# A change to a kernel

A Trainium2 kernel in raw Bass. Each change is traced through the code before it is run; then its result is given, and at the end why.

## The inputs

From the reference program:

~~~python
D_MODEL = 1024
BATCH = 1
SEQ = 2048
DEPTH = 1
EPS = 1e-6
NEG_INF = -1e30
ATTN_HEADS = 8
ATTN_KV_HEADS = 2
ATTN_HEAD_DIM = 64
ATTN_WIDTH = ATTN_HEADS * ATTN_HEAD_DIM
ATTN_KV_WIDTH = ATTN_KV_HEADS * ATTN_HEAD_DIM
WINDOW = 128
BLOCK = 128
NUM_BUCKETS = 32
MAX_DISTANCE = 128
GLA_HEADS = 4
GLA_KEY_DIM = 64
GLA_VALUE_DIM = 128
GLA_KEY_WIDTH = GLA_HEADS * GLA_KEY_DIM
GLA_WIDTH = GLA_HEADS * GLA_VALUE_DIM
GLA_GATE_RANK = 16
GLA_GATE_NORMALIZER = 16.0
GLA_CHUNK = 64
MIX_WIDTH = ATTN_WIDTH + GLA_WIDTH
SPLIT_SIZES = (ATTN_WIDTH, ATTN_KV_WIDTH, ATTN_KV_WIDTH, ATTN_WIDTH,
               GLA_KEY_WIDTH, GLA_KEY_WIDTH, GLA_WIDTH, GLA_WIDTH, GLA_GATE_RANK)
N_IN = sum(SPLIT_SIZES)
kernel_name = "hybrid_swa_sink_gla_parallel_heads"
_drawn_inputs = setup_inputs
def setup_inputs(seed: int = 0) -> dict:
    key = jax.random.key(seed)
    ks = jax.random.split(key, 11)
    nrm = jax.random.normal
    return {
        "x": nrm(ks[0], (BATCH, SEQ, D_MODEL), jnp.float32),
        "norm_gain": 1.0 + 0.01 * nrm(ks[1], (DEPTH, D_MODEL), jnp.float32),
        "w_in": nrm(ks[2], (DEPTH, D_MODEL, N_IN), jnp.float32) * D_MODEL ** -0.5,
        "w_gate_up": nrm(ks[3], (DEPTH, GLA_GATE_RANK, GLA_KEY_WIDTH), jnp.float32) * GLA_GATE_RANK ** -0.5,
        "b_gate": 0.1 * nrm(ks[4], (DEPTH, GLA_KEY_WIDTH), jnp.float32),
        "rel_bias": 0.1 * nrm(ks[5], (NUM_BUCKETS, ATTN_HEADS), jnp.float32),
        "sinks": 0.5 * nrm(ks[6], (DEPTH, ATTN_HEADS), jnp.float32),
        "gla_norm_gain": 1.0 + 0.01 * nrm(ks[7], (DEPTH, GLA_VALUE_DIM), jnp.float32),
        "w_out": nrm(ks[8], (DEPTH, MIX_WIDTH, D_MODEL), jnp.float32) * MIX_WIDTH ** -0.5,
        "final_norm_gain": 1.0 + 0.01 * nrm(ks[9], (D_MODEL,), jnp.float32),
    }
def setup_inputs(seed=0):
    import zlib
    import numpy as np
    out = dict(_drawn_inputs(seed))
    spreads = {}
    factors = {'norm_gain': 6.528,
     'b_gate': 3.321,
     'rel_bias': 8.0,
     'sinks': 8.0,
     'gla_norm_gain': 8.0,
     'final_norm_gain': 5.703}
    for name, (base, spread) in spreads.items():
        noise = np.random.default_rng([zlib.crc32(name.encode()), seed]).standard_normal(out[name].shape)
        drawn = base * np.exp(spread * noise) if base else spread * noise
        out[name] = __import__('jax').numpy.asarray(drawn.astype(out[name].dtype))
    for name, factor in factors.items():
        out[name] = (out[name] * factor).astype(out[name].dtype)
    return out
~~~

## The kernel

This version passes the check below. Parts that the changes do not touch are left out, as marked.

~~~python
from contextlib import ExitStack
import numpy as np
import concourse.bass as bass
from concourse import mybir
F32 = mybir.dt.float32
F32R = mybir.dt.float32r
BF16 = mybir.dt.bfloat16
ALU = mybir.AluOpType
ACT = mybir.ActivationFunctionType
P = 128
D = 1024
S = 2048
T = S // P
KT = D // P
# ... lines 15 to 20 left out
GH, GK, GV, GR, GC = 4, 64, 128, 16, 64
# ... lines 22 to 29 left out
N_IN = C_R + GR
HALF = KT // 2
NW = 512
G_ZA, G_ZG, G_KV, G_Q, G_QK, G_V, G_OUT0, G_OUT1 = range(8)
# ... lines 34 to 51 left out
def a_filled(t, k):
    return 9 * t + (k - 3)
def a_bank(k):
# ... lines 55 to 66 stand in the diff
    if isinstance(t, int) and t == T:
        return 4 * t - 4 + g
    return 4 * t + (g - 2)
def acc_prior(t, g):
    if isinstance(t, int) and t == 0:
        return 0
    if isinstance(t, int) and t == T:
        return 2 * t + (g - 4) // 2
    return 2 * t + (g // 2 - 1)
def is_t(t, n):
    return isinstance(t, int) and t == n
def steps(eng, body):
    body(0, 0)
    body(1, 1)
    with eng.Fori(2, T - 2, 2) as t:
# ... lines 82 to 85 left out
def hybrid_block(nc, x, norm_gain, w_in, w_gate_up, b_gate, rel_bias, sinks, gla_norm_gain, w_out,
                 final_norm_gain, out):
    x_t = x.rearrange("o (t p) d -> (o t) p d", p=P)
    out_t = out.rearrange("o (t p) d -> (o t) p d", p=P)
# ... lines 90 to 95 stand in the diff
            return ctx.enter_context(nc.sbuf_tensor(name, shape, dt))
        def bank(name):
            return ctx.enter_context(nc.psum_tensor(name, [P, 512], F32))
        def sem(name):
            return ctx.enter_context(nc.semaphore(name))
        w_block = [sb(f"w_block{i}", [P, 2, KT, NW], F32R) for i in range(3)]
        xb = sb("xb", [P, 2, D])
        ht = sb("ht", [P, 2, 2, KT, P], F32R)
# ... lines 104 to 106 left out
        stage_r = sb("stage_r", [P, KT, GR])
        ident = sb("ident", [P, P])
# ... lines 109 to 115 left out
        w_r = sb("w_r", [P, KT, 2 * GR], F32R)
        r_t = sb("r_t", [2 * GR + 1, P])
        w_up = sb("w_up", [2 * GR + 1, GKW])
# ... lines 119 to 128 left out
        x_loaded = [sem(f"x_loaded{i}") for i in range(2)]
# ... lines 130 to 145 left out
        ss_ready = sem("ss_ready")
        ms_ready = sem("ms_ready")
# ... lines 148 to 153 stand in the diff
            eng.sem_inc(held, 1)
        def square_x(act, n, slot, loads):
            act.wait_ge(x_loaded[slot], loads)
            nc.scalar.activation(junk[:], xb[:, slot, :], ACT.Square,
                                 accum_out=ss[:, slot:slot + 1]).then_inc(ss_ready, 1)
        def rstd_x(pool, n, slot):
            pool.wait_ge(ss_ready, n + 1)
            hold(pool)
            nc.gpsimd.tensor_scalar(ms[:, slot:slot + 1], ss[:, slot:slot + 1], 1.0 / D, EPS,
                                    ALU.mult, ALU.add).then_inc(ms_ready, 1)
            pool.wait_ge(ms_ready, n + 1)
            nc.gpsimd.tensor_tensor(rstd[:, slot:slot + 1], ms[:, slot:slot + 1], half[:, 0:1],
                                    ALU.pow).then_inc(rstd_ready, 1)
        def scale_x(dve, n, slot):
            dve.wait_ge(rstd_ready, n + 1)
            nc.vector.tensor_scalar(xb[:, slot, :], xb[:, slot, :], rstd[:, slot:slot + 1], None,
                                    ALU.mult).then_inc(h_ready, 1)
        def raw_pair(g, i):
            if g == G_OUT1:
                return raw_out[:, i % 2]
            return raw_w[:, i]
        def load_raw(sp, g, i):
            c0, n = G_COLS[g]
            if g == G_OUT1:
# ... lines 178 to 201 left out
        def split_hi(act, g, kts):
            for kt in kts:
                raw, dst, gain = split_views(g, kt)
                if g >= G_QK and kt == 0:
                    act.wait_ge(acc_filled, 4 * T - (3, 2, 0, 0)[g - G_QK])
                if g == G_OUT1 and kt == 0:
                    act.wait_ge(w_lo, split_count(G_OUT0, KT - 1))
                if g == G_OUT1:
                    act.wait_ge(raw_out_loaded[(kt // 2) % 2], 32 * (kt // 4 + 1))
                else:
                    act.wait_ge(raw_loaded[kt // 2], 32 * (g + 1))
                nc.scalar.activation(dst[:, 0], raw, ACT.Copy, scale=gain).then_inc(w_hi, 1)
        def split_lo(dve, g, kts):
            for kt in kts:
                raw, dst, gain = split_views(g, kt)
                dve.wait_ge(w_hi, split_count(g, kt))
                nc.vector.scalar_tensor_tensor(out=dst[:, 1], in0=raw, scalar=gain, in1=dst[:, 0].bitcast(F32),
                                               op0=ALU.mult, op1=ALU.subtract).then_inc(w_lo, 1)
        def split_r_hi():
            nc.scalar.wait_ge(raw_r_loaded, 16)
            for kt in range(KT):
                nc.scalar.activation(w_r[:, kt, 0:GR], stage_r[:, kt, :], ACT.Copy,
                                     scale=gain_col[:, kt:kt + 1]).then_inc(w_r_hi, 1)
        def split_r_lo():
            for kt in range(KT):
                nc.vector.wait_ge(w_r_hi, kt + 1)
# ... lines 228 to 233 stand in the diff
        oa = bank("oa")
        with ExitStack() as pa:
# ... lines 236 to 252 left out
            acc_filled = sem("acc_filled")
            acc_drained = [sem(f"acc_drained{i}") for i in range(2)]
            tp_filled = sem("tp_filled")
# ... lines 256 to 276 left out
            def a_data(eng, t, k):
                eng.wait_ge(tp_drained[a_bank(k)], a_prior(t, k) + 1)
        with ExitStack() as pb:
# ... lines 280 to 284 left out
            mix_t = sbb("mix_t", [P, 2, KT, P], F32R)
# ... lines 286 to 310 left out
            rb = tp[2]
# ... lines 312 to 317 left out
            b_acc_filled = sem("b_acc_filled")
            b_acc_drained = [sem(f"b_acc_drained{i}") for i in range(2)]
            b_tp_filled = sem("b_tp_filled")
            b_tp_drained = [sem(f"b_tp_drained{i}") for i in range(2)]
            r_filled = sem("r_filled")
            rt_copied = sem("rt_copied")
# ... lines 324 to 344 left out
            mix_hi = sem("mix_hi")
# ... lines 346 to 356 left out
            def b_data(eng, t, k):
                eng.wait_ge(b_tp_drained[k % 2], b_prior(t, k) + 1)
# ... lines 359 to 361 left out
        with nc.Block() as block:
            @block.sync
            def _(sp):
                sp.dma_start(xb[:, 0, :], x_t[0]).then_inc(x_loaded[0], 16)
# ... lines 366 to 369 left out
                sp.dma_start(xb[:, 1, :], x_t[1]).then_inc(x_loaded[1], 16)
# ... lines 371 to 375 left out
                sp.dma_start(w_up[0:GR, :], w_gate_up[0]).then_inc(const_loaded, 16)
                sp.dma_start(w_up[GR:2 * GR, :], w_gate_up[0]).then_inc(const_loaded, 16)
                sp.dma_start(w_up[2 * GR:, :], b_gate).then_inc(const_loaded, 16)
                for g in (G_ZG, G_KV, G_Q):
# ... lines 380 to 388 left out
                sp.wait_ge(tp_filled, 2)
                sp.dma_start(xb[:, 0, :], x_t[2]).then_inc(x_loaded[0], 16)
                sp.dma_start(stage_r[:], w_in_k[:, :, C_R:N_IN]).then_inc(raw_r_loaded, 16)
# ... lines 392 to 397 stand in the diff
                    if not (isinstance(t, int) and t == 0):
# ... lines 399 to 407 stand in the diff
                    step(t, 0, t + 3)
# ... lines 409 to 416 left out
                for i in range(2):
                    load_raw(sp, G_OUT1, i)
# ... lines 419 to 421 left out
                sp.dma_start(yb[:, 0, :], x_t[0]).then_inc(y_loaded[0], 16)
                sp.dma_start(gain_row[:], final_norm_gain.partition_broadcast(P))\
                  .then_inc(gain_loaded_b, 16)
                sp.wait_ge(mixa_stored, 16 * T)
# ... lines 426 to 431 stand in the diff
                        sp.dma_start(out_t[t - 2], yb[:, p, :]).then_inc(out_stored[p], 16)
                    if is_t(t, T):
                        return
                    if not is_t(t, 0):
                        settle(sp)
                        sp.wait_ge(b_tp_filled, b_filled(t, 1))
                        sp.dma_start(mix[:], mix_dram[t]).then_inc(mix_loaded, 16)
                        if not is_t(t, 1):
# ... lines 440 to 457 stand in the diff
                sp.dma_start(out_t[T - 1], yb[:, (T - 1) % 2, :]).then_inc(out_stored[(T - 1) % 2], 16)
# ... lines 459 to 461 left out
            def _(pool):
                nc.gpsimd.memset(half[:], -0.5).then_inc(const_set, 1)
                nc.gpsimd.memset(ident[:], 0.0).then_inc(ident_set, 1)
                pool.wait_ge(ident_set, 1)
                nc.gpsimd.affine_select(out=ident[:], in_=ident[:], compare_op=ALU.not_equal,
                                        fill=1.0, base=0, pattern=[[-1, P]],
                                        channel_multiplier=1).then_inc(ident_set, 1)
                nc.gpsimd.memset(r_t[:], 1.0).then_inc(const_set, 1)
# ... lines 470 to 473 left out
                rstd_x(pool, 0, 0)
# ... lines 475 to 484 left out
                def step(t, p):
                    first = isinstance(t, int) and t == 0
                    tail = isinstance(t, int) and t == T
                    if not tail:
                        rstd_x(pool, t + 1, 1 - p)
# ... lines 490 to 492 left out
                        if not (isinstance(t, int) and t < 2):
# ... lines 494 to 504 left out
                    if not tail:
                        pool.wait_ge(rec_ready, 4 * t + 4)
                        pool.wait_ge(acc_drained[1], 2 * t + 1)
                        if not (isinstance(t, int) and t < 2):
# ... lines 509 to 519 left out
                def step(t, p):
                    if not is_t(t, 0):
                        pool.wait_ge(at_copied, t)
                        hold(pool)
                        nc.gpsimd.affine_select(
                            out=a_t[:], in_=a_t[:], compare_op=ALU.is_ge, fill=0.0, base=0,
# ... lines 526 to 533 stand in the diff
                        nc.gpsimd.tensor_scalar(ms4[:], ss4[:], 1.0 / GV, EPS, ALU.mult, ALU.add)\
                            .then_inc(ms4_ready, 1)
# ... lines 536 to 554 left out
            def _(act):
                nc.scalar.preload_act_table_set("natural_log_exp_and_others")
# ... lines 557 to 562 stand in the diff
                                         ACT.Copy).then_inc(h_hi, 1)
                split_hi(act, G_ZA, range(2))
                for j in range(2):
                    act.wait_ge(tp_filled, j + 1)
                    nc.scalar.activation(ht[:, 0, 0, HALF * j:HALF * j + HALF, :],
                                         tp[j][:, :].rearrange("p (k c) -> p k c", c=P),
                                         ACT.Copy).then_inc(h_hi, 1)
                split_hi(act, G_ZA, range(2, KT))
                split_hi(act, G_ZG, range(KT))
                def step(t, p):
                    first = isinstance(t, int) and t == 0
                    second = isinstance(t, int) and t == 1
                    tail = isinstance(t, int) and t == T
                    cols = P if second else 2 * P
                    if not tail:
                        square_x(act, t + 1, 1 - p, 8 * t + (16 if p == 0 else 24))
                    if not first:
                        act.wait_ge(tp_filled, a_filled(t, 0))
                        nc.scalar.activation(q2t[:, 0:4, :], tp[a_bank(0)][:, :].rearrange(
                            "p (h c) -> p h c", c=P), ACT.Copy).then_inc(tp_drained[a_bank(0)], 1)
                    def exp_z(j):
                        act.wait_ge(acc_filled, 4 * t + (j + 1))
# ... lines 585 to 588 left out
                        nc.scalar.activation(ez[:, 2 + j, :], acc[j][:, :], ACT.Copy)\
# ... lines 590 to 596 left out
                    def probs_t_out(j):
                        act.wait_ge(tp_filled, a_filled(t, 2 + j))
                        b = a_bank(2 + j)
                        src = tp[b][:, :].rearrange("p (h s c) -> p h s c", h=2, s=2)
                        nc.scalar.activation(probs_t[:, 2 * j:2 * j + 2, 0:cols // P, :], src[:, :, 0:cols // P, :],
                                             ACT.Copy).then_inc(tp_drained[b], 1)
                    last = isinstance(t, int) and t == T - 1
                    if not tail:
                        exp_z(0)
                    if first:
                        split_hi(act, G_KV, range(KT))
                    if last:
                        split_hi(act, G_QK, range(2))
                    if tail:
                        split_hi(act, G_V, range(4, 8))
                    if not first:
                        exps(0)
                    if last:
                        split_hi(act, G_QK, range(2, 4))
# ... lines 616 to 622 left out
                    if first:
                        split_hi(act, G_Q, range(KT))
                    if not first:
                        probs_t_out(2)
                    if last:
                        split_hi(act, G_QK, range(4, 8))
                    if not tail:
                        h_part_hi(t, 0, 1 - p)
                        h_part_hi(t, 1, 1 - p)
                        act.wait_ge(tp_filled, a_filled(t, 8))
                        nc.scalar.activation(k2t[:, :, p, :, :], tp[a_bank(8)][:, :].rearrange(
                            "p (s h c) -> p s h c", s=2, h=AKV), ACT.Copy)\
                            .then_inc(tp_drained[a_bank(8)], 1)
                        act.wait_ge(acc_filled, 4 * t + 4)
                        if not first:
                            act.wait_ge(tp_filled, a_filled(t, 1))
                        nc.scalar.activation(q2[:, :, 0:AD], acc[1][:, :].rearrange(
                            "p (h d) -> p h d", d=AD), ACT.Copy, scale=AD ** -0.5).then_inc(q_hi, 1)
                    if is_t(t, T - 2):
                        split_r_hi()
                    if last:
                        split_hi(act, G_V, range(4))
                steps(act, step)
                pass_a_done(act)
                def hi_part(t, k, dst, counter):
                    act.wait_ge(b_tp_filled, b_filled(t, k))
                    nc.scalar.activation(dst, tp[k % 2][:, :].rearrange("p (k c) -> p k c", c=P),
                                         ACT.Copy).then_inc(counter, 1)
                def square_y(t, p):
# ... lines 652 to 671 stand in the diff
                            "p (j c) -> p j c", c=P), ACT.Copy)
# ... lines 673 to 679 stand in the diff
                                             scale=GK ** -0.5)
                        nc.scalar.activation(qk[:, GKW:], acc[0][:, GKW:], ACT.Copy)\
                            .then_inc(b_acc_drained[0], 1)
                        act.wait_ge(r_filled, 2 * t + 2)
                        if not first:
                            act.wait_ge(ls_ready, t)
                        y = rb[:, 256:512]
                        nc.scalar.activation(l_b[:], y, ACT.Abs).then_inc(l_ready, 1)
                        act.wait_ge(l_ready, 3 * t + 1)
# ... lines 689 to 695 stand in the diff
                        nc.scalar.activation(fexp[:], fsum[:], ACT.Exp, scale=1.0 / GATE_NORM)\
                            .then_inc(fexp_ready, 1)
                    if not first:
                        act.wait_ge(o_filled, t)
                        if not is_t(t, 1):
# ... lines 701 to 704 left out
                    if not tail:
# ... lines 706 to 708 left out
                        nc.scalar.activation(e_dn[:], bb, ACT.Exp, scale=-1.0 / GATE_NORM)\
# ... lines 710 to 724 stand in the diff
                square_y(T + 1, 1)
            @block.vector
            def _(dve):
                nc.vector.memset(line, NEG).then_inc(line_set, 1)
                nc.vector.memset(zline, 0.0).then_inc(line_set, 1)
                scale_x(dve, 0, 0)
                dve.wait_ge(ident_set, 2)
                nc.vector.tensor_copy(ident_r[:], ident[:]).then_inc(ident_set, 1)
                split_lo(dve, G_ZA, range(2))
                for j in range(2):
                    dve.wait_ge(h_hi, j + 1)
                    nc.vector.tensor_tensor(ht[:, 0, 1, HALF * j:HALF * j + HALF, :],
                                            tp[j][:, :].rearrange("p (k c) -> p k c", c=P),
                                            ht[:, 0, 0, HALF * j:HALF * j + HALF, :].bitcast(F32),
                                            ALU.subtract).then_inc(tp_drained[j], 1)
                split_lo(dve, G_ZA, range(2, KT))
                split_lo(dve, G_ZG, range(KT))
                def step(t, p):
                    first = isinstance(t, int) and t == 0
                    second = isinstance(t, int) and t == 1
                    tail = isinstance(t, int) and t == T
# ... lines 746 to 761 left out
                    def recip(j, c):
                        dve.wait_ge(e1_ready, 2 * t + (j + 1))
                        nc.vector.reciprocal(ez[:, j, 256 * c:256 * c + 256],
                                             ez[:, j, 256 * c:256 * c + 256]).then_inc(rec_ready, 1)
                    def probs_t_out(j):
                        dve.wait_ge(tp_filled, a_filled(t, 2 + j))
                        b = a_bank(2 + j)
                        src = tp[b][:, :].rearrange("p (h s c) -> p h s c", h=2, s=2)
                        nc.vector.tensor_copy(probs_t[:, 2 * j:2 * j + 2, 0:cols // P, :],
                                              src[:, :, 0:cols // P, :]).then_inc(tp_drained[b], 1)
                    if not tail:
                        scale_x(dve, t + 1, 1 - p)
                    last_tile = isinstance(t, int) and t == T - 1
                    if first:
                        split_lo(dve, G_KV, range(KT))
                        split_lo(dve, G_Q, range(KT))
                    if not first:
                        dve.wait_ge(tp_filled, a_filled(t, 1))
                        nc.vector.tensor_copy(q2t[:, 4:8, :], tp[a_bank(1)][:, :].rearrange(
                            "p (h c) -> p h c", c=P)).then_inc(tp_drained[a_bank(1)], 1)
                        if tail:
                            split_lo(dve, G_V, range(4, 6))
# ... lines 784 to 786 left out
                    if last_tile:
                        split_lo(dve, G_QK, range(2))
                    if tail:
                        split_lo(dve, G_V, range(6, 8))
                    if not (first or tail):
                        recip(0, 0)
# ... lines 793 to 796 left out
                    if last_tile:
                        split_lo(dve, G_QK, range(2, 4))
                    if not (first or tail):
                        recip(0, 1)
# ... lines 801 to 808 left out
                    if last_tile:
                        split_lo(dve, G_QK, range(4, 8))
                    if not tail:
                        if not first:
                            recip(1, 0)
                        dve.wait_ge(acc_filled, 4 * t + 3)
                        if not first:
                            dve.wait_ge(tp_filled, a_filled(t, 0))
# ... lines 817 to 835 left out
                    if not tail:
                        for k in range(2):
                            dve.wait_ge(h_hi, 2 * t + (3 + k))
                            nc.vector.tensor_tensor(
                                ht[:, 1 - p, 1, HALF * k:HALF * k + HALF, :],
                                tp[a_bank(6 + k)][:, :].rearrange("p (k c) -> p k c", c=P),
                                ht[:, 1 - p, 0, HALF * k:HALF * k + HALF, :].bitcast(F32),
                                ALU.subtract).then_inc(tp_drained[a_bank(6 + k)], 1)
# ... lines 844 to 857 stand in the diff
                        split_lo(dve, G_V, range(4))
# ... lines 859 to 861 left out
                def lo_part(t, k, dst, hi, counter, count):
                    dve.wait_ge(counter, count)
                    nc.vector.tensor_tensor(dst, tp[k % 2][:, :].rearrange("p (k c) -> p k c", c=P),
                                            hi.bitcast(F32), ALU.subtract).then_inc(b_tp_drained[k % 2], 1)
                def finish(t, p):
                    if is_t(t, 2):
                        dve.wait_ge(gain_loaded_b, 16)
                    dve.wait_ge(rsy_ready, t - 1)
                    nc.vector.scalar_tensor_tensor(out=yb[:, p, :], in0=yb[:, p, :], scalar=rsy[:, p:p + 1],
                                                   in1=gain_row[:], op0=ALU.mult, op1=ALU.mult)\
# ... lines 872 to 879 stand in the diff
                        dve.wait_ge(u_filled, t)
                        dve.wait_ge(state_ready, 2 * t)
# ... lines 882 to 889 stand in the diff
                                                       in1=l_b[:], op0=ALU.min, op1=ALU.subtract)\
# ... lines 891 to 901 left out
                            .then_inc(fsum_ready, 1)
# ... lines 903 to 910 stand in the diff
                        if not first:
                            dve.wait_ge(x_state, t)
# ... lines 913 to 918 stand in the diff
                            last = nc.vector.tensor_tensor(mix_g[:, o], o_b[o], mix_g[:, o], ALU.mult)
                        last.then_inc(mix_ready, 1)
                        lo_part(t, 1, mix_t[:, 1, HALF:KT, :], mix_t[:, 0, HALF:KT, :], mix_hi, 2 * t)
                    if not tail:
                        dve.wait_ge(decay_ready, t + 1)
                        dve.wait_ge(b_tp_filled, b_filled(t, 2))
                        nc.vector.tensor_tensor(q_dec[:], tp[0][:, 0:2 * P].rearrange(
# ... lines 926 to 936 stand in the diff
                        for g in range(2):
                            dve.wait_ge(b_acc_filled, acc_use(t, 2 + g) + 1)
# ... lines 939 to 946 left out
            def _(pe):
                def h_transposes(t, k, slot, xslot):
                    b = a_bank(6 + k)
                    for c in range(4):
                        kt = HALF * k + c
                        last = nc.tensor.transpose(tp[b][:, c * P:(c + 1) * P],
                                                   xb[:, xslot, kt * P:(kt + 1) * P], ident[:])
                    last.then_inc(tp_filled, 1)
                def project_b(b, g, p, kts, unsplit):
                    for kt in kts:
                        if unsplit:
                            pe.wait_ge(w_lo, split_count(g, kt))
                        for i, (a, w) in enumerate(((0, 0), (0, 1), (1, 0))):
                            last = nc.tensor.matmul(acc[b][:, :], ht[:, p, a, kt, :],
                                                    w_home[g][:, w, kt, :],
                                                    start=(kt == 0 and i == 0), stop=(kt == KT - 1 and i == 2))
                    if KT - 1 in kts:
                        last.then_inc(b_acc_filled, 1)
                def project_r(p):
                    for kt in range(KT):
                        for s in range(2):
                            last = nc.tensor.matmul(rb[0:2 * GR, 0:P], w_r[:, kt, :], ht[:, p, s, kt, :],
                                                    start=(kt == 0 and s == 0), stop=(kt == KT - 1 and s == 1))
                    last.then_inc(r_filled, 1)
                pe.wait_ge(ident_set, 2)
                pe.wait_ge(h_ready, 1)
                for j in range(2):
                    for c in range(4):
                        kt = HALF * j + c
                        last = nc.tensor.transpose(tp[j][:, c * P:(c + 1) * P],
                                                   xb[:, 0, kt * P:(kt + 1) * P], ident[:])
                    last.then_inc(tp_filled, 1)
                def step(t, p):
                    first = isinstance(t, int) and t == 0
                    second = isinstance(t, int) and t == 1
                    tail = isinstance(t, int) and t == T
                    def project(g, halves):
                        b, n = g % 2, G_COLS[g][1]
                        if 0 in halves and not (first and g < 2):
                            pe.wait_ge(acc_drained[b], 2 * t + g // 2)
                        for half_ in halves:
                            for kt in range(HALF * half_, HALF * half_ + HALF):
                                if first:
                                    pe.wait_ge(w_lo, split_count(g, kt))
                                hi, lo = ht[:, p, 0, kt, :], ht[:, p, 1, kt, :]
                                for i, (a, w) in enumerate(((hi, 0), (hi, 1), (lo, 0))):
                                    last = nc.tensor.matmul(acc[b][:, 0:n], a, w_home[g][:, w, kt, :],
                                                            start=(kt == 0 and i == 0),
                                                            stop=(kt == KT - 1 and i == 2))
                        if 1 in halves:
                            last.then_inc(acc_filled, 1)
                    def q_transposes(k):
# ... lines 999 to 1004 left out
                        last.then_inc(tp_filled, 1)
# ... lines 1006 to 1021 left out
                    def probs_transposes(j):
# ... lines 1023 to 1029 left out
                        last.then_inc(tp_filled, 1)
                    def attend(h0):
# ... lines 1032 to 1035 left out
                        for h in range(h0, h0 + 4):
                            if h % 2 == 0:
                                a_data(pe, t, 2 + h // 2)
# ... lines 1039 to 1045 left out
                    if tail:
                        for k in range(2):
                            a_data(pe, t - 1, 6 + k)
# ... lines 1049 to 1071 left out
                    else:
                        for k in range(2):
                            a_data(pe, t - 1, 6 + k)
                    project(G_ZA, (0,))
# ... lines 1076 to 1078 left out
                    project(G_ZA, (1,))
                    if not first:
                        scores(0)
                    project(G_ZG, (0,))
                    if not first:
                        scores(4)
                    project(G_ZG, (1,))
# ... lines 1086 to 1088 left out
                    project(G_KV, (0,))
# ... lines 1090 to 1093 left out
                    project(G_KV, (1,))
                    if not first:
                        attend(4)
                    pe.wait_ge(h_ready, t + 2)
# ... lines 1098 to 1104 stand in the diff
                        for h in range(AKV):
                            last = nc.tensor.matmul(
                                tp[a_bank(8)][:, (2 * s + h) * P:(2 * s + h + 1) * P],
# ... lines 1108 to 1118 stand in the diff
                    def output(g, kts):
                        if 0 in kts:
                            acc_free(2 + g)
                        for kt in kts:
                            if second:
                                pe.wait_ge(w_lo, split_count(G_OUT0 + g, kt))
                            for i, (a, w) in enumerate(((0, 0), (0, 1), (1, 0))):
                                last = nc.tensor.matmul(acc[g][:, :], mix_t[:, a, kt, :],
# ... lines 1127 to 1129 left out
                        if KT - 1 in kts:
                            last.then_inc(b_acc_filled, 1)
                    def mix_transposes():
                        tp_free(0)
                        pe.wait_ge(mix_loaded, 16 * t)
                        for c in range(HALF):
                            last = nc.tensor.transpose(tp[0][:, c * P:(c + 1) * P],
# ... lines 1137 to 1143 stand in the diff
                        for b in range(3):
# ... lines 1145 to 1155 stand in the diff
                            pe.wait_ge(x_state, t - 1)
                            pe.wait_ge(at_copied, t - 1)
# ... lines 1158 to 1164 left out
                    if not (first or tail):
# ... lines 1166 to 1172 stand in the diff
                            rows = slice(GK * (h % 2), GK * (h % 2) + GK)
# ... lines 1174 to 1180 left out
                    if not tail:
                        pe.wait_ge(rt_copied, t + 1)
                        for j in range(2):
                            last = nc.tensor.matmul(rb[:, 256 + j * P:256 + (j + 1) * P],
                                                    w_up[:, j * P:(j + 1) * P], r_t[:],
# ... lines 1186 to 1193 stand in the diff
                        pe.wait_ge(state_ready, 2 * t)
# ... lines 1195 to 1204 left out
                        else:
                            mix_transposes()
# ... lines 1207 to 1209 left out
                    if not first:
                        tp_free(1)
                        pe.wait_ge(mix_ready, t)
                        for c in range(HALF):
                            last = nc.tensor.transpose(tp[1][:, c * P:(c + 1) * P],
                                                       mix[:, AW + c * P:AW + (c + 1) * P], ident[:])
                        last.then_inc(b_tp_filled, 1)
                    if not tail:
                        tp_free(2)
                        acc_data(pe, t, 0)
                        for c in range(4):
                            last = nc.tensor.transpose(tp[0][:, c * P:(c + 1) * P],
                                                       qk[:, c * P:(c + 1) * P], ident[:])
                        last.then_inc(b_tp_filled, 1)
# ... lines 1224 to 1246 stand in the diff
                        last.then_inc(b_tp_filled, 1)
# ... lines 1248 to 1252 left out
def kernel(**inputs):
# ... lines 1254 to 1259 left out
    for name in _INS:
        a = _np.ascontiguousarray(inputs[name])
        arrays[f"in_{name}_dram"] = a
        args.append(nc.dram_tensor(f"in_{name}_dram", a.shape, _mybir.dt.from_np(a.dtype),
                                   kind="ExternalInput").ap())
    args.append(nc.dram_tensor("out_0_dram", (1, S, D), F32, kind="ExternalOutput").ap())
# ... lines 1266 to 1268 left out
~~~

## The check

Each version is built for the chip and then run in the instruction-level simulator with its race detector on. The run must end, and the outputs must be finite and agree with the reference within bounds. A version can fail by a data race, a semaphore race, a deadlock, NaN or inf, wrong values, a read of memory that it has not written, or a refusal by the build. The simulator fills memory that was never written with NaN and refuses most reads of bytes that still belong to an earlier tile. The race detector takes semaphore waits and drains, with what follows from them, as order. Queue order serves between TensorE's matmuls and transposes, except in the row-tile case below; on another engine it does not order a compute instruction's write after an earlier compute instruction's read, whatever the distance. It also counts as data races, when nothing orders them, two engines on one PSUM bank and 32-partition quadrant, reads included; two matmuls from different row tiles of one tiling mode into one bank and quadrant; and two Pool instructions in which different Q7 cores both read or both write the same 16 partitions, the cores being counted from each operand's start partition. A wait on an engine's compute instruction covers its earlier compute instructions. Most reads of SBUF or PSUM bytes last written under another tensor's name are refused, padding included.

## Change 1, to the kernel above

~~~diff
--- before.py
+++ after.py
@@ -55,12 +55,10 @@
     return (k + 2) % 3
 def a_prior(t, k):
     return 3 * t + (k - 4) // 3
-def b_short(t, k):
-    return isinstance(t, int) and (t == T or (t == T - 1 and k == 5))
 def b_filled(t, k):
-    return 6 * t + (k - (3 if b_short(t, k) else 1))
+    return 4 * t + (k - 1)
 def b_prior(t, k):
-    return 3 * t + (k // 2 - (2 if b_short(t, k) else 1))
+    return 2 * t + (k // 2 - 1)
 def acc_use(t, g):
     if isinstance(t, int) and t == 0:
         return g
@@ -90,6 +88,7 @@
     w_in_k = w_in.rearrange("l (k p) n -> (l p) k n", p=P)
     w_out_k = w_out.rearrange("l (k p) n -> (l p) k n", p=P)
     mix_dram = nc.dram_tensor("mix_scratch", (T, P, D), F32).ap()
+    ht_dram = nc.dram_tensor("ht_scratch", (T, P, 2 * KT * P), F32).ap()
     line_dram = nc.dram_tensor("bias_lines", (AH, P, 3 * P), F32)
     with ExitStack() as ctx:
         def sb(name, shape, dt=F32):
@@ -148,6 +147,8 @@
         rstd_ready = sem("rstd_ready")
         h_ready = sem("h_ready")
         h_hi = sem("h_hi")
+        ht_stored = [sem(f"ht_stored{i}") for i in range(2)]
+        ht_loaded = [sem(f"ht_loaded{i}") for i in range(2)]
         def settle(eng):
             eng.wait_ge(ident_set, 2)
         def hold(eng):
@@ -228,6 +229,8 @@
                 nc.vector.scalar_tensor_tensor(
                     out=w_r[:, kt, GR:], in0=stage_r[:, kt, :], scalar=gain_col[:, kt:kt + 1],
                     in1=w_r[:, kt, 0:GR].bitcast(F32), op0=ALU.mult, op1=ALU.subtract).then_inc(w_r_lo, 1)
+        def ht_bytes(slot):
+            return ht[:, slot].rearrange("p s k c -> p (s k c)").bitcast(F32)
         acc = [bank(f"acc{i}") for i in range(2)]
         tp = [bank(f"tp{i}") for i in range(3)]
         sc = [bank(f"sc{i}") for i in range(2)]
@@ -392,6 +395,10 @@
                 for i in range(HALF):
                     load_raw(sp, G_QK, i)
                 def step(t, p, index):
+                    if not is_t(t, 0):
+                        settle(sp)
+                        a_data(sp, t - 1, 7)
+                        sp.dma_start(ht_dram[t], ht_bytes(p)).then_inc(ht_stored[p], 16)
                     settle(sp)
                     sp.wait_ge(gate_ready, 2 * t + 2)
                     sp.dma_start(mix_dram[t, :, AW:D], gate_g[:, p, :]).then_inc(gate_stored, 16)
@@ -399,9 +406,10 @@
                         settle(sp)
                         sp.wait_ge(mixa_ready, t)
                         sp.dma_start(mix_dram[t - 1, :, 0:AW], mixa[:, 1 - p, :]).then_inc(mixa_stored, 16)
-                    settle(sp)
-                    sp.wait_ge(tp_filled, a_filled(t, 7))
-                    sp.dma_start(xb[:, 1 - p, :], x_t[index]).then_inc(x_loaded[1 - p], 16)
+                    if not (isinstance(t, int) and t > T - 3):
+                        settle(sp)
+                        sp.wait_ge(tp_filled, a_filled(t, 7))
+                        sp.dma_start(xb[:, 1 - p, :], x_t[index]).then_inc(x_loaded[1 - p], 16)
                 step(0, 0, 3)
                 step(1, 1, 4)
                 with sp.Fori(2, T - 4, 2) as t:
@@ -426,6 +434,15 @@
                 sp.wait_ge(gate_stored, 16 * T)
                 sp.dma_start(mix[:], mix_dram[0]).then_inc(mix_loaded, 16)
                 def step(t, p):
+                    if not (isinstance(t, int) and t >= T - 1):
+                        if is_t(t, 0):
+                            sp.wait_ge(ht_stored[0], 8 * T - 16)
+                            sp.wait_ge(ht_stored[1], 8 * T)
+                            sp.wait_ge(acc_filled, 4 * T)
+                        else:
+                            settle(sp)
+                            sp.wait_ge(b_acc_filled, acc_use(t - 1, 1) + 1)
+                        sp.dma_start(ht_bytes(1 - p), ht_dram[t + 1]).then_inc(ht_loaded[1 - p], 16)
                     if not (isinstance(t, int) and t < 2):
                         settle(sp)
                         sp.wait_ge(y_scaled, t - 1)
@@ -440,18 +457,14 @@
                             settle(sp)
                             sp.wait_ge(out_stored[p], 8 * t if p == 0 else 8 * t - 8)
                         sp.dma_start(yb[:, p, :], x_t[t]).then_inc(y_loaded[p], 16)
-                    if not (isinstance(t, int) and t > T - 4):
-                        settle(sp)
-                        sp.wait_ge(b_tp_filled, b_filled(t, 4))
-                        sp.dma_start(xb[:, 1 - p, :], x_t[t + 3]).then_inc(x_loaded[1 - p], 16)
                 step(0, 0)
                 for i in range(2, HALF):
                     load_raw(sp, G_OUT1, i)
                 step(1, 1)
-                with sp.Fori(2, T - 4, 2) as t:
+                with sp.Fori(2, T - 2, 2) as t:
                     step(t, 0)
                     step(t + 1, 1)
-                for t in range(T - 4, T + 1):
+                for t in range(T - 2, T + 1):
                     step(t, t % 2)
                 settle(sp)
                 sp.wait_ge(y_scaled, T)
@@ -526,8 +539,6 @@
                             pattern=[[0, 2], [0, 2], [1, P]], channel_multiplier=-1).then_inc(at_masked, 1)
                     if not (isinstance(t, int) and t < 2):
                         scale_y(t, p)
-                    if not (isinstance(t, int) and t >= T - 1):
-                        rstd_x(pool, t + (T + 1), 1 - p)
                     if not is_t(t, 0):
                         pool.wait_ge(ss4_ready, 4 * t)
                         hold(pool)
@@ -557,6 +568,8 @@
                 square_x(act, 0, 0, 16)
                 act.wait_ge(gain_loaded, 16)
                 def h_part_hi(t, k, slot):
+                    if k == 0 and not (isinstance(t, int) and t < 2):
+                        act.wait_ge(ht_stored[slot], 8 * t - (0 if slot else 8))
                     act.wait_ge(tp_filled, a_filled(t, 6 + k))
                     nc.scalar.activation(ht[:, slot, 0, HALF * k:HALF * k + HALF, :],
                                          tp[a_bank(6 + k)][:, :].rearrange("p (k c) -> p k c", c=P),
@@ -652,20 +665,16 @@
                     act.wait_ge(b_acc_drained[1], acc_prior(t - 1, 3) + 1)
                     nc.scalar.activation(junk_y[:], yb[:, p, :], ACT.Square,
                                          accum_out=ssy[:, p:p + 1]).then_inc(ssy_ready, 1)
-                def r_out(t):
-                    act.wait_ge(r_filled, 2 * t + 1)
-                    nc.scalar.activation(r_t[0:2 * GR, :], rb[0:2 * GR, 0:P], ACT.Copy)\
-                        .then_inc(rt_copied, 1)
                 def step(t, p):
                     first, tail = is_t(t, 0), is_t(t, T)
+                    if tail:
+                        hi_part(t, 0, mix_t[:, 0, 0:HALF, :], mix_hi)
                     if not (isinstance(t, int) and t < 2):
                         square_y(t, p)
-                    if first:
-                        r_out(t)
-                    if not (isinstance(t, int) and t >= T - 1):
-                        square_x(act, t + (T + 1), 1 - p, 8 * t + 8 * T + (16 if p == 0 else 24))
-                    if not (first or tail):
-                        r_out(t)
+                    if not tail:
+                        act.wait_ge(r_filled, 2 * t + 1)
+                        nc.scalar.activation(r_t[0:2 * GR, :], rb[0:2 * GR, 0:P], ACT.Copy)\
+                            .then_inc(rt_copied, 1)
                     if not first:
                         act.wait_ge(at_filled, t)
                         nc.scalar.activation(a_t[:, 0, :, :], at[0][:, 0:2 * P].rearrange(
@@ -673,7 +682,7 @@
                         nc.scalar.activation(a_t[:, 1, :, :], at[1][:, 0:2 * P].rearrange(
                             "p (j c) -> p j c", c=P), ACT.Copy).then_inc(at_copied, 1)
                     if is_t(t, 1):
-                        split_hi(act, G_OUT1, range(KT))
+                        split_hi(act, G_OUT1, range(HALF))
                     if not tail:
                         act.wait_ge(b_acc_filled, acc_use(t, 0) + 1)
                         nc.scalar.activation(qk[:, 0:GKW], acc[0][:, 0:GKW], ACT.Copy,
@@ -689,7 +698,7 @@
                         nc.scalar.activation(l_b[:], l_b[:], ACT.Exp, scale=-1.0).then_inc(l_ready, 1)
                         act.wait_ge(l_ready, 3 * t + 2)
                         nc.scalar.activation(l_b[:], l_b[:], ACT.Ln, bias=1.0).then_inc(l_ready, 1)
-                    if not first:
+                    if not (first or tail):
                         hi_part(t, 0, mix_t[:, 0, 0:HALF, :], mix_hi)
                     if not tail:
                         act.wait_ge(fsum_ready, t + 1)
@@ -710,15 +719,14 @@
                             .then_inc(decay_ready, 1)
                         act.wait_ge(b_acc_filled, acc_use(t, 1) + 1)
                         nc.scalar.activation(vb[:], acc[1][:, :], ACT.Copy).then_inc(b_acc_drained[1], 1)
+                    if is_t(t, 1):
+                        split_hi(act, G_OUT1, range(HALF, KT))
                     if not first:
                         hi_part(t, 1, mix_t[:, 0, HALF:KT, :], mix_hi)
-                    if not (isinstance(t, int) and t >= T - 1):
-                        for k in range(2):
-                            hi_part(t, 3 + k, ht[:, 1 - p, 0, HALF * k:HALF * k + HALF, :], h_hi)
                     if first:
                         split_hi(act, G_OUT0, range(KT))
                     if not tail:
-                        act.wait_ge(b_tp_filled, b_filled(t, 5))
+                        act.wait_ge(b_tp_filled, b_filled(t, 3))
                         nc.scalar.activation(k_tok[:], tp[1][:, 0:2 * P].rearrange(
                             "p (j c) -> p j c", c=P), ACT.Copy).then_inc(b_tp_drained[1], 1)
                 steps(act, step)
@@ -844,14 +852,17 @@
                         if first:
                             recip(0, 0)
                             recip(0, 1)
-                            recip(1, 0)
-                        recip(1, 1)
+                        else:
+                            recip(1, 1)
                         dve.wait_ge(q_hi, t + 1)
                         nc.vector.scalar_tensor_tensor(
                             out=q2[:, :, AD:2 * AD],
                             in0=acc[1][:, :].rearrange("p (h d) -> p h d", d=AD), scalar=AD ** -0.5,
                             in1=q2[:, :, 0:AD].bitcast(F32), op0=ALU.mult, op1=ALU.subtract)\
                             .then_inc(acc_drained[1], 1)
+                    if first:
+                        recip(1, 0)
+                        recip(1, 1)
                     if is_t(t, T - 2):
                         split_r_lo()
                     if last_tile:
@@ -872,8 +883,8 @@
                         .then_inc(y_scaled, 1)
                 def step(t, p):
                     first, tail = is_t(t, 0), is_t(t, T)
-                    if not (isinstance(t, int) and t >= T - 1):
-                        scale_x(dve, t + (T + 1), 1 - p)
+                    if tail:
+                        lo_part(t, 0, mix_t[:, 1, 0:HALF, :], mix_t[:, 0, 0:HALF, :], mix_hi, 2 * t - 1)
                     if not (isinstance(t, int) and t < 2):
                         finish(t, p)
                     if not (first or tail):
@@ -882,8 +893,6 @@
                         if is_t(t, 1):
                             split_lo(dve, G_OUT1, range(HALF))
                         nc.vector.tensor_tensor(state_x[:], u_b, state[:], ALU.add).then_inc(x_state, 1)
-                        if is_t(t, 1):
-                            split_lo(dve, G_OUT1, range(HALF, KT))
                     if not tail:
                         dve.wait_ge(l_ready, 3 * t + 3)
                         nc.vector.scalar_tensor_tensor(out=ls_b[:], in0=rb[:, 256:512], scalar=0.0,
@@ -903,8 +912,9 @@
                         nc.vector.tensor_tensor(b_b[:, :, 0, :], b_b[:, :, 0, :],
                                                 bl[:, p, :, 0:1].to_broadcast((P, 2, GC)),
                                                 ALU.subtract).then_inc(b_mid, 1)
-                    if not first:
+                    if not (first or tail):
                         lo_part(t, 0, mix_t[:, 1, 0:HALF, :], mix_t[:, 0, 0:HALF, :], mix_hi, 2 * t - 1)
+                    if not first:
                         dve.wait_ge(o_filled, t)
                     if not tail:
                         dve.wait_ge(fexp_ready, t + 1)
@@ -913,6 +923,8 @@
                         for j in range(2):
                             nc.vector.tensor_scalar(state[:, j, :], state_x[:, j, :], fexp[:, j:j + 1], None,
                                                     ALU.mult).then_inc(state_ready, 1)
+                    if is_t(t, 1):
+                        split_lo(dve, G_OUT1, range(HALF, KT))
                     if not first:
                         dve.wait_ge(mixg_scaled, t)
                         for o in range(2):
@@ -926,11 +938,6 @@
                             "p (j c) -> p j c", c=P), e_up[:], ALU.mult)
                         nc.vector.tensor_tensor(k_dec[:], tp[0][:, 2 * P:4 * P].rearrange(
                             "p (j c) -> p j c", c=P), e_dn[:], ALU.mult).then_inc(b_tp_drained[0], 1)
-                    if not (isinstance(t, int) and t >= T - 1):
-                        for k in range(2):
-                            lo_part(t, 3 + k, ht[:, 1 - p, 1, HALF * k:HALF * k + HALF, :],
-                                    ht[:, 1 - p, 0, HALF * k:HALF * k + HALF, :], h_hi,
-                                    2 * t + (2 * T + 3 + k))
                     if first:
                         split_lo(dve, G_OUT0, range(KT))
                     if not first:
@@ -1098,7 +1105,7 @@
                     for k in range(2):
                         pe.wait_ge(tp_drained[a_bank(6 + k)], a_prior(t, 6 + k))
                         h_transposes(t, k, 1 - p, 1 - p)
-                    project(G_Q, (0,))
+                    project(G_Q, (0, 1) if first else (0,))
                     pe.wait_ge(tp_drained[a_bank(8)], a_prior(t, 8))
                     pe.wait_ge(acc_drained[0], 2 * t + 2)
                     for s in range(2):
@@ -1108,11 +1115,11 @@
                                 k2[:, s, h, :, :].rearrange("p c d -> p (c d)"), ident_r[:],
                                 start=True, stop=True)
                     last.then_inc(tp_filled, 1)
-                    project(G_Q, (1,))
+                    if not first:
+                        project(G_Q, (1,))
                 steps(pe, step)
                 def step(t, p):
                     first, second, tail = is_t(t, 0), is_t(t, 1), is_t(t, T)
-                    last_prep = isinstance(t, int) and t >= T - 1
                     def acc_free(g):
                         if not (first or (second and acc_prior(t, g) < 1)):
                             pe.wait_ge(b_acc_drained[g % 2], acc_prior(t, g))
@@ -1137,7 +1144,7 @@
                                                        mix[:, c * P:(c + 1) * P], ident[:])
                         last.then_inc(b_tp_filled, 1)
                     def tp_free(k):
-                        if not (first and k < 4):
+                        if not (first and k >= 2):
                             pe.wait_ge(b_tp_drained[k % 2], b_prior(t, k))
                     if first:
                         pe.wait_ge(mixa_ready, T)
@@ -1145,11 +1152,12 @@
                             pe.wait_ge(tp_drained[b], 3 * T + (1, 1, 0)[b])
                     if not tail:
                         if not first:
-                            for k in range(2):
-                                b_data(pe, t - 1, 3 + k)
+                            pe.wait_ge(ht_loaded[p], 8 * t + (0 if p == 0 else 8))
                         if not first:
                             pe.wait_ge(ls_ready, t)
                             project_r(p)
+                    if tail:
+                        mix_transposes()
                     if not first:
                         b_data(pe, t - 1, 2)
                         if not second:
@@ -1166,7 +1174,7 @@
                         acc_free(0)
                         project_b(0, G_QK, p, range(HALF), False)
                     if not (first or tail):
-                        b_data(pe, t - 1, 5)
+                        b_data(pe, t - 1, 3)
                         acc_data(pe, t - 1, 1)
                         pe.wait_ge(at_copied, t)
                         for h in range(GH):
@@ -1186,8 +1194,7 @@
                                                     start=True, stop=True)
                         last.then_inc(r_filled, 1)
                     if tail:
-                        mix_transposes()
-                        pe.wait_ge(b_tp_drained[0], b_prior(t, 0) + 1)
+                        b_data(pe, t, 0)
                         output(0, range(HALF))
                     if not first:
                         pe.wait_ge(at_masked, t)
@@ -1224,23 +1231,11 @@
                     if not (first or tail):
                         b_data(pe, t, 0)
                         output(0, range(HALF))
-                    if not last_prep:
-                        pe.wait_ge(h_ready, t + (T + 2))
-                        for k in range(2):
-                            tp_free(3 + k)
-                            for c in range(HALF):
-                                kt = HALF * k + c
-                                last = nc.tensor.transpose(tp[(3 + k) % 2][:, c * P:(c + 1) * P],
-                                                           xb[:, 1 - p, kt * P:(kt + 1) * P], ident[:])
-                            last.then_inc(b_tp_filled, 1)
                     if not first:
                         b_data(pe, t, 1)
                         output(0, range(HALF, KT))
                     if not tail:
-                        if last_prep:
-                            b_data(pe, t, 1)
-                        else:
-                            tp_free(5)
+                        tp_free(3)
                         b_data(pe, t, 2)
                         for j in range(2):
                             last = nc.tensor.transpose(tp[1][:, j * P:(j + 1) * P], k_dec[:, j, :], ident[:])
~~~

### Trace

1. Hunks in order.
- a: `b_filled` becomes `4t+k-1`, `b_prior` becomes `2t+k//2-1`; `b_short` removed.
- b: new DRAM `ht_dram`, shape (16,128,2048) F32.
- c: semaphores `ht_stored[2]`, `ht_loaded[2]`.
- d: `ht_bytes(slot)`, an F32 view of the F32R tile `ht`.
- e: SP pass A stores `ht` slot p to `ht_dram[t]` for t≥1; `xb` loads skipped for t>13.
- f: SP pass B loads `ht_dram[t+1]` into slot 1-p; `xb` loads removed; loop bounds T-2.
- g: Pool pass B loses `rstd_x`.
- h: ACT `h_part_hi` waits on `ht_stored`; pass B loses `square_x` and the `ht` parts; `G_OUT1` split in halves; tail `hi_part` moved first; `k_tok` uses k=3.
- i: DVE first-step `recip(1,*)` moved later; pass B loses `scale_x` and the `ht` parts; `split_lo` and tail `lo_part` moved.
- j: PE first-step `project(G_Q,(0,1))`; `tp_free` condition; wait on `ht_loaded`; tail `mix_transposes` moved; k=5 becomes k=3; h transposes removed.

2. Is the DMA operand legal? Both sides of each `ht` DMA are F32: `ht_bytes` bitcasts and `ht_dram` is F32. The Trainium skill, "DMA: Bandwidth & Descriptors", states that a cast needs the GpSimd queue and that a float32r destination always casts. The bitcast destination is F32, so no cast is asked of SP. The merged dims `(s k c)` of one slot are contiguous: 2·8·128 = 2048 elements, 8 KiB per partition, matching the DRAM row. The load writes under the name `ht`, which PE reads. Whether the build accepts an F32R matmul operand produced by a DMA through an F32 view, the Trainium skill does not say. No SBUF is added.

3. Store ordering, pass A. Step t waits `a_data(sp,t-1,7)`: bank `a_bank(7)`=0, value `a_prior(t-1,7)+1` = 3(t-1)+2. For t=1 that is 2. Bank 0 increments: prologue (1), then step 0's k=7 subtract (2). For t=2 it is 5: step 1 adds k=1 (3), k=4 (4), k=7 (5). DVE runs k=6 then k=7, each after `h_hi`, so both lo halves and both ACT hi halves of tile t precede the store. PE reading the same slot at the same time is read against read in SBUF.

4. Overwrite after a store. `h_part_hi(t,0,1-p)` writes the slot holding tile t-1. t=2: slot 1, wait 16, the store of tile 1. t=3: slot 0, wait 24-8=16, the store of tile 2. t=4: slot 1, wait 32, tiles 1 and 3. t=15: slot 0, wait 112, tiles 2..14, seven stores. t=0 and t=1 overwrite slots never stored. DVE's lo write follows through `h_hi`. Could two stores share a semaphore in flight? The store of tile t+2 needs the rewritten slot, which waited for store t, so one at a time.

5. Totals at the pass boundary. `ht_stored[0]`: 112 = 8·16-16. `ht_stored[1]`: tiles 1..15, eight stores, 128 = 8·16. These match the waits, provided the left-out SP tail runs steps to t=15; lines 409 to 416 are left out. Pass A step 15 still builds slot 0 from `xb` slot 0, loaded at t=13 (1-p=0, the last load kept), and the projections made for pass B step 0 read it. The index used at t=13 is left out. The dropped loads at t=14,15 fed only the removed pass B squares. The last `square_x` wait, t=15: 120+24=144; `x_loaded[0]` has two prologue loads plus t=1,3..13, nine loads, 144.

6. Loads, pass B. t=0 writes slot 1. Its readers were PE step 15 projections, ending with `G_Q` at `acc_filled`=64, and the store of tile 15; both are waited. t≥1 waits `acc_use(t-1,1)+1`. t=1: 2, the `G_V` projection of step 0, which read slot 0. t=2: `acc_use(1,1)`=3, wait 4; fills run step 0: 1,2; step 1: QK 3, V 4. Is `project_r` covered? It stands at the top of the PE step, before `G_QK`, and matmuls complete in order. For step 0 its place is left out; `rt_copied` gating and `r_filled` put it ahead of the printed `w_up` matmuls, which does not by itself put it before fill 2. PE waits `ht_loaded[p]`: t=1, 16; t=2, 16; t=3, 32; t=15, 128 from loads t=0,2..14. A second load to a slot needs PE's fills past that wait, so each value has one meaning.

7. `b_tp` counts. Step 0 fills k=2 (1), k=3 (2); step 1 fills 3,4,5,6; `b_filled(1,0)`=3, `(1,3)`=6. Drains: bank 0, step 0 k=2 gives 1; `tp_free(0)` at t=1 waits `b_prior`=1; k=0 drains to 2, `tp_free(2)` waits 2; `b_data(1,2)` waits 3. Bank 1: step 0 `k_tok` gives 1; t=1 `tp_free(1)` 1, `tp_free(3)` 2, `b_data(1,3)` 3. At step 0, k=2 and k=3 skip the wait; the pass A `tp_drained` waits cover both banks. Tail: `b_filled(16,0)`=63, `(16,1)`=64; SP's `b_filled(t,1)`=4t agrees.

8. Waits lost with the removed blocks. PE lost `b_data(t-1,3+k)` on `ht`, replaced by `ht_loaded`, and a `tp_free` pair. The `k_dec` transposes into `tp[1]` keep `tp_free(3)`. `k_tok` rewrite against PE's read in step t: ACT waits `b_filled(t,3)`, a later PE instruction. `r_t` rewrite waits `r_filled` 2t+1, after the earlier `w_up` matmuls. `rb` rewrite keeps `ls_ready` t, and `rt_copied` precedes the `w_up` matmuls. `mix_t` hi rewrite waits `b_filled(t,0)`; lines 1248 to 1252, which hold the place of the previous step's `output(1)`, are left out. `junk`, `ss`, `ms` lose writers only.

9. Tail reorder: a cycle? PE's `mix_transposes` needs `tp_free(0)`=31 (step 15 k=2 drain) and `mix_loaded` 256. The initial load gives 16; SP step t loads after fill 4t, so t=15 gives 256 after fill 60. ACT's moved `hi_part` needs fill 63, DVE's needs `mix_hi` 31; neither blocks anything PE needs earlier. `b_data(pe,16,0)` = 32, the same expression as before. If `output(1)` of step 15 reads `mix_t`, it precedes fill 63 on PE.

10. Pass A first step. PE now finishes `G_Q` (fill 4) before waiting `acc_drained[0]`≥2. DVE waits fill 3, does the lo parts, `recip(0,*)`, then `q_hi` 1. ACT reaches `q_hi` after the `k2t` copy, which needs `a_filled(0,8)`=5, which needs `acc_drained[0]`≥2. Its second increment, DVE's, sits in left-out lines 817 to 835, ahead of the DVE lo parts, so the moved `recip(1,*)` is not on that chain. Pool waits `rec_ready` 4, then `acc_drained[1]`; the count per step stays 4, in the same order. `recip(1,c)` keeps its `e1_ready` wait. `G_Q` start needs `acc_drained[1]`≥1 from `G_ZG`; that drain's lines are left out.

11. `G_OUT1` split at t=1. ACT does kt 0..3 early, kt 4..7 after `vb`; DVE mirrors it. PE's `output(1)` waits `w_lo` per kt. ACT's second half needs `raw_out_loaded` 64, from SP loads i=2,3, issued before SP step 1. PE step 1 now needs only the t=0 `ht` load, issued earlier. Those raw loads presumably wait on the first-half `w_lo`; `load_raw` is left out. DVE's second half waits on ACT past `vb` (fill 4), which stands before PE's `mix_ready` wait only if `G_V` precedes it; the SP and ACT orders printed are consistent with that.

12. Weighing. All printed counts agree on first, middle and last trips, and no certain fault follows. The riskiest new access is the load into `ht_bytes(1-p)`, closed for t≥2 by `sp.wait_ge(b_acc_filled, acc_use(t - 1, 1) + 1)` and PE's `ht_loaded` wait. The open point is build acceptance of DMA-written F32R operands. The forecast is a pass.

Verdict before the run: it passes the check (chance of passing: 62 in 100).

### Result

The version passed the check.

## Why change 1 passed

A near version failed with a semaphore race:

~~~text
SemaphoreRace: Activation (I-975) waits for semaphore $127 ht_stored >= 16, which can be met by SP (I-139) (incremented it to 16) and also by SP (I-166) (incremented it to 32): on hardware the wait may pass after either.
~~~

From that version to this one:

~~~diff
--- before.py
+++ after.py
@@ -148,5 +148,5 @@
         h_ready = sem("h_ready")
         h_hi = sem("h_hi")
-        ht_stored = sem("ht_stored")
+        ht_stored = [sem(f"ht_stored{i}") for i in range(2)]
         ht_loaded = [sem(f"ht_loaded{i}") for i in range(2)]
         def settle(eng):
@@ -399,5 +399,5 @@
                         settle(sp)
                         a_data(sp, t - 1, 7)
-                        sp.dma_start(ht_dram[t], ht_bytes(p)).then_inc(ht_stored, 16)
+                        sp.dma_start(ht_dram[t], ht_bytes(p)).then_inc(ht_stored[p], 16)
                     settle(sp)
                     sp.wait_ge(gate_ready, 2 * t + 2)
@@ -437,5 +437,6 @@
                     if not (isinstance(t, int) and t >= T - 1):
                         if is_t(t, 0):
-                            sp.wait_ge(ht_stored, 16 * (T - 1))
+                            sp.wait_ge(ht_stored[0], 8 * T - 16)
+                            sp.wait_ge(ht_stored[1], 8 * T)
                             sp.wait_ge(acc_filled, 4 * T)
                         else:
@@ -569,5 +570,5 @@
                 def h_part_hi(t, k, slot):
                     if k == 0 and not (isinstance(t, int) and t < 2):
-                        act.wait_ge(ht_stored, 16 * t - 16)
+                        act.wait_ge(ht_stored[slot], 8 * t - (0 if slot else 8))
                     act.wait_ge(tp_filled, a_filled(t, 6 + k))
                     nc.scalar.activation(ht[:, slot, 0, HALF * k:HALF * k + HALF, :],
~~~

The easiest place to break was the completion count of the new `ht` stores. The Trainium skill, "DMA: Bandwidth & Descriptors", states the rule: two DMAs in flight on one semaphore can fill a count of 16 together before either has landed, so each in-flight slot needs its own semaphore. The message reports such a wait: it may pass after either of two SP increments of `ht_stored`.

The near version had one `ht_stored`, and ACT waited `16 * t - 16`, which is 16 at t=2. That is likely I-975, with I-139 and I-166 likely the stores of tiles 1 and 2. The store of tile 2 waits `settle(sp)` and `a_data(sp, t - 1, 7)`, `tp_drained[0]` at 5; neither includes completion of tile 1's store. Both could be in flight, and ACT could overwrite slot 1 while it was still being read.

With `then_inc(ht_stored[p], 16)` and `act.wait_ge(ht_stored[slot], 8 * t - (0 if slot else 8))`, the t=2 wait for 16 counts slot 1 alone. The next store from slot 1, tile 3, needs `tp_drained[0]` at 8. That count includes DVE's subtract, which waits on `h_hi`, which ACT raises after that wait. Each slot therefore has one store in flight.

The F32-view DMA into `ht` built and simulated; on the chip it is not run.

The trace in hindsight. The forecast was right. Step 4 decided it by showing one store in flight per semaphore; step 12 ranked the load riskier than this store count.

Step 8, "`junk`, `ss`, `ms` lose writers only", is false: the removed `rstd_x` also read `ss` and `ms`. Step 11, "needs only the t=0 `ht` load", is false: `mix_transposes` waits `mix_loaded` 16 and `output` waits `w_lo` for `G_OUT1`. Step 5, "fed only the removed pass B squares", is false too: the removed `scale_x` and PE's removed transposes also read those `xb` slots. None of the three changes the outcome.

Steps 5, 6, 8, 10 and 11 rested partly on left-out lines; step 11 guessed the waits in `load_raw`. The result settles build acceptance from step 2 and shows no deadlock in the simulator.

To carry over. When a change adds DMA stores from a double-buffered tile and a later writer learns of their completion only from a wait for a count short of the total, check that each slot has its own semaphore, or that the stores sharing one are ordered. For such a wait, also check that the next store on its semaphore is ordered behind the wait for the previous one or behind the previous one's completion.
